# A change to a kernel

A Trainium2 kernel in raw Bass. Each change is traced through the code before it is run; then its result is given, and at the end why.

## The inputs

From the reference program:

~~~python
D_MODEL = 1024
BATCH = 1
SEQ = 512
DEPTH = 1
PLE_DIM = 256
D_MIX = D_MODEL
W_GRP = D_MIX // 4
N_HEADS_GRP = 4
HEAD_DIM = W_GRP // N_HEADS_GRP
GMLP_CHUNK = 128
RGLRU_CONV = 4
RGLRU_C = 8.0
HGRN_CHUNK = 64
POOL_WINDOWS = (2, 4, 8, 16)
D_FF = 2816
FFN_CONV = 3
EPS = 1e-6
COLS_A = 2 * W_GRP
COLS_B = 2 * W_GRP
COLS_C = 4 * W_GRP
COLS_D = W_GRP
OFF_B = COLS_A
OFF_C = OFF_B + COLS_B
OFF_D = OFF_C + COLS_C
D_PROJ = OFF_D + COLS_D
DEPTH_2 = 2
HEAD_DIM_2 = 64
ATTN_Q_HEADS = 8
ATTN_KV_HEADS = 2
ATTN_GROUP = ATTN_Q_HEADS // ATTN_KV_HEADS
ATTN_WIDTH = ATTN_Q_HEADS * HEAD_DIM_2
ATTN_KV_WIDTH = ATTN_KV_HEADS * HEAD_DIM_2
WINDOW = 128
ATTN_BLOCK = 128
RWKV_HEADS = 8
RWKV_WIDTH = RWKV_HEADS * HEAD_DIM_2
DECAY_LORA = 64
ICLR_LORA = 64
GATE_LORA = 128
RWKV_SIZES = (RWKV_WIDTH, RWKV_WIDTH, RWKV_WIDTH, DECAY_LORA, ICLR_LORA, GATE_LORA)
RWKV_COLS = sum(RWKV_SIZES)
RWKV_LN_EPS = 64e-5
RET_HEADS = 8
RET_WIDTH = RET_HEADS * HEAD_DIM_2
RET_CHUNK = 128
def setup_inputs(seed=0):
    out = dict(first_inputs(seed))
    for name, value in second_inputs(seed + 1).items():
        if name != "x":
            out[name + "_2"] = value
    return out
def setup_inputs(seed=0):
    import zlib
    import numpy as np
    out = dict(_drawn_inputs(seed))
    spreads = {}
    factors = {'a_ln_g': 8.0,
     'a_ln_b': 7.787,
     'b_ba': 8.0,
     'b_bx': 8.0,
     'c_norm_g': 5.286,
     'norm2_g': 2.71,
     'norm3_g': 26.327,
     'attn_q_norm_g_2': 8.0,
     'attn_k_norm_g_2': 8.0,
     'attn_sinks_2': 147.906,
     'rwkv_w2_2': 8.0,
     'rwkv_a0_2': 3.614,
     'rwkv_k_k_2': 7.183,
     'rwkv_k_a_2': 5.912,
     'rwkv_lnx_g_2': 6.065,
     'rwkv_lnx_b_2': 5.984,
     'norm2_g_2': 2.706}
    for name, (base, spread) in spreads.items():
        noise = np.random.default_rng([zlib.crc32(name.encode()), seed]).standard_normal(out[name].shape)
        drawn = base * np.exp(spread * noise) if base else spread * noise
        out[name] = jnp.asarray(drawn.astype(out[name].dtype))
    for name, factor in factors.items():
        out[name] = (out[name] * factor).astype(out[name].dtype)
    return out
~~~

## The kernel

This version passes the check below. Parts that the changes do not touch are left out, as marked.

~~~python
from contextlib import ExitStack
import numpy as np
import concourse.bass as bass
from concourse import mybir
F32, F32R, U32 = mybir.dt.float32, mybir.dt.float32r, mybir.dt.uint32
ACT, ALU = mybir.ActivationFunctionType, mybir.AluOpType
AX = mybir.AxisListType
P = 128
T = 512
NT = T // P
D = 1024
DC = D // P
LAYERS = 2
HD = 64
CH = 64
FFC = 2816 // P
PARTS = (8, 8, 6)
EPS = 1e-6
LN_EPS = 64e-5
DECAY = float(np.exp(-0.5))
B1_IN, X_OUT, O_PAIRS, PE_PAIRS = 9, 4, 24, 8
FFN_PAIRS = sum(PARTS) + X_OUT * len(PARTS)
B1_PAIRS = B1_IN + X_OUT + FFN_PAIRS + PE_PAIRS
RW_PAIRS, RET_PAIRS, AT_PAIRS = 7, 8, 3
LAYER_PAIRS = RW_PAIRS + RET_PAIRS + AT_PAIRS + O_PAIRS + X_OUT + FFN_PAIRS
G_N1, G_N2, G_N3, G_FIN, G_L = 0, 1, 2, 3, 4
V_MU, V_W0, V_A0, V_KK, V_KA, V_RK, V_LNG, V_LNB, V_GQ, V_GK, V_SINK = 0, 14, 18, 22, 26, 30, 34, 38, 42, 43, 44
V_N = 52
U_CW, U_CB, U_BA, U_BX, U_LAM, U_CN, U_DS, U_FW, U_FB = 0, 8, 10, 12, 14, 16, 18, 20, 20 + 3 * 2 * FFC
U_N = U_FB + 2 * FFC
def shape_constants():
# ... lines 32 to 37 left out
    c["eps"] = np.tile(np.array([EPS, LN_EPS]), (P, 1))
    half = HD // 2
# ... lines 40 to 56 left out
    lev = [(i[:, None] // (2 * m) == i[None, :] // (2 * m)) & (i[:, None] % (2 * m) < m) & (i[None, :] % (2 * m) >= m)
           for m in (1, 2, 4, 8, 16, 32, 64)]
# ... lines 59 to 61 left out
    c["reset64"] = np.tile((t % CH != 0) * 1.0, (P, 1))
    c["reset128"] = np.tile((t % P != 0) * 1.0, (P, 1))
# ... lines 64 to 71 left out
KEEP = [("ident", (P,)), ("headones", (P,)), ("ones", (P,)), ("eps", (2,)), ("gains", (9, DC)), ("vec2", (V_N,))]
FIRST = [("hgmask", (8, P)), ("reset128", (T,)), ("invcnt", (2, T)), ("causal", (P,)), ("vec1", (U_N,)),
         ("wa", (2, P)), ("wx", (2, P)), ("dw", (2, P)), ("ws", (4, P)), ("lng", (2 * P,)), ("lnb", (2 * P,)),
         ("bs", (2, P))]
RWKV = [("w2", (4, P)), ("a2", (4, P)), ("g2", (4, P)), ("rwmask", (4, P)), ("lev", (6, P)), ("reset64", (T,))]
RETAT = [("swap", (P,)), ("cos", (T,)), ("sin", (T,)), ("xi", (4, P)), ("dmat", (2, 4, P)), ("zeta", (8,)), ("cdecay", (4,)),
         ("atmask", (NT, 2 * P))]
def build(nc, dram, out):
    ctx = ExitStack()
    with ctx:
        at = [16512]
        def place(name, shape, dt=F32, offset=None):
            n = 4 * int(np.prod(shape))
            if offset is None:
                offset = at[0]
                at[0] += (n + 31) // 32 * 32
            return nc.alloc_sbuf_tensor_at(name, [P, *shape], dt, offset=offset), offset
# ... lines 89 to 97 left out
        K = {}
# ... lines 99 to 135 left out
        emb_lo, _ = place("emb_lo", (2, T), F32R, offset=emb_at + C4 // 2)
        emb, _ = place("emb", (2, T), F32, offset=emb_at + C4)
        assert emb_at + 3 * C4 // 2 <= rt_at and base + 4 * sum(int(np.prod(shape)) for _, shape in FIRST) <= emb_at
        rw = {}
        for name, shape in (("AR", (4, 2, P)), ("bon", (4, P)), ("sq", (4, P)), ("tokB", (T,)),
                            ("tokK", (T,)), ("tokV", (T,)), ("tokA", (T,)), ("W", (T,)), ("U", (T,)), ("S", (4, P)),
                            ("pc", (4, 2))):
            rw[name], _ = place("rw_" + name, shape)
        lo_at, hi_at = at[0], at[0] + 2 * C4
        for k, name in enumerate(("kp", "b", "kk", "Lr", "Lp", "Dl", "eP", "eM")):
            rw[name], _ = place("rw_" + name, (4, P), offset=lo_at + 4 * T * k)
        rw["SC"], _ = place("rw_SC", (8, 4, P), offset=lo_at)
        for k, name in enumerate(("G", "X", "Y", "TL")):
            rw[name], _ = place("rw_" + name, (8, P), offset=hi_at + 4 * T * 2 * k)
        for k, name in enumerate(("BT", "KT", "BH", "KH", "VT")):
            rw[name], _ = place("rw_" + name, (4, P), offset=hi_at + 4 * T * (2 + k))
        assert hi_at + 2 * C4 <= 229376, hi_at
        at[0] = scratch
        mixed, _ = place("mixed", (DC, T))
        ffn = {}
        for name in ("sq", "t", "act", "h"):
            ffn[name], h_at = place("ffn_" + name, (T,))
        mixer = at[0]
        for name, shape in (("pad", (2, T + 2)), ("cv", (2, T))):
            ffn[name], _ = place("ffn_" + name, shape)
# ... lines 161 to 182 left out
        acc = [ctx.enter_context(nc.psum_tensor(f"acc{s}", [P, T], F32)) for s in range(2)]
        bank = [ctx.enter_context(nc.psum_tensor(f"bank{s}", [P, T], F32)) for s in range(6)]
        def sem(name):
            return ctx.enter_context(nc.semaphore(name))
# ... lines 187 to 192 left out
        sumsq_ready, stat_ready, root_ready = sem("sumsq_ready"), sem("stat_ready"), sem("root_ready")
        xg_ready, hid_ready = sem("xg_ready"), sem("hid_ready")
        y_ready, x_in, squared = sem("y_ready"), [sem(f"x_in{c}") for c in range(DC)], sem("squared")
        h_pre, h_act = sem("h_pre"), sem("h_act")
        x_final, stored = sem("x_final"), sem("stored")
        pool_turn, act_turn, pe_turn, dve_turn = sem("pool_turn"), sem("act_turn"), sem("pe_turn"), sem("dve_turn")
        s1 = {n: sem("b1_" + n) for n in (
            "z", "vT", "iev", "act1", "vn", "wm", "sv", "conv", "ri", "sig", "la", "ea", "mlt", "scan", "hx", "hl", "lf", "lv",
            "ex", "qk", "sc", "scev", "kh", "khT", "khv", "o", "kv", "st", "on", "os", "osq", "pool", "dwy", "sqr",
            "gel", "sil")}
        s2 = {n: sem("rw_" + n) for n in (
            "z", "lora_in", "lora", "pre", "sig", "kkr", "nrm_in", "nrm", "rn", "root", "L", "exp", "opk", "ops", "tr", "tok",
            "sc", "scev", "g1", "x", "xev", "tl", "y", "yi", "xg", "xgev", "w", "wev", "ah", "ahev", "u", "uev", "sread", "st", "stev", "yo",
            "ysb", "ysum", "yc", "ysq", "yvar", "yroot", "done")}
        s3 = {n: sem("rt_" + n) for n in (
            "z", "sw", "vf", "vT", "rot", "sc", "st", "ktr", "kz", "vt", "o", "rev", "osb", "osum", "root", "silu", "done")}
        s4 = {n: sem("an_" + n) for n in (
            "sq", "ss", "root", "kn", "qc", "sc", "mx", "p", "pn", "pT", "pTe", "o", "done")}
        o_gate, o_sig = sem("o_gate"), sem("o_sig")
        load_wait = 16
        def bc(ap, n):
            return ap.unsqueeze(2).to_broadcast([ap.shape[0], ap.shape[1], n])
        def mid(ap, n):
            return ap.unsqueeze(1).to_broadcast([ap.shape[0], n, ap.shape[1]])
        def r3(ap, k):
            return ap.rearrange("p (a b) -> p a b", a=k)
        def bits(ap):
            return ap.bitcast(F32)
        def tile_of(t, a, k, n):
            return t[:, a:a + k, bass.ts(n, P)]
        block = ctx.enter_context(nc.Block())
        @block.sync
        def _(sp):
            def load(pairs, names, I0, index=None, from_pair=0):
                def one(i):
                    for s in range(2):
                        src = dram[names[s]] if index is None else dram[names[s]][index]
                        n = src.shape[-1]
                        sp.wait_ge(w_split[s], I0 + i + 1)
                        sp.sem_inc(pe_turn, 1)
                        sp.dma_start(raw[:, s, 0:n], src[i + from_pair, s] if len(src.shape) == 4 else src[i + from_pair]).then_inc(raw_in[s], 16)
                with sp.Fori(0, pairs) as i:
                    one(i)
# ... lines 236 to 239 left out
            I = 0
# ... lines 241 to 244 left out
            load(X_OUT, ("w1_out", "w1_out"), I); I += X_OUT
            for k, n in enumerate(PARTS):
                load(n, (f"w1_up{k}",) * 2, I); I += n
                load(X_OUT, (f"w1_down{k}",) * 2, I); I += X_OUT
            sp.dma_start(emb[:], dram["p"]).then_inc(first_in, 16)
            load(PE_PAIRS, ("w1_pg", "w1_pe"), I); I += PE_PAIRS
            with sp.Fori(0, LAYERS) as l:
                I = B1_PAIRS + l * LAYER_PAIRS
# ... lines 253 to 271 left out
        def _(pool):
# ... lines 273 to 287 left out
            def ffn_split(I):
                for n in PARTS:
                    split(n, (DC, DC), I); I = I + n
                    split(X_OUT, (n, n), I); I = I + X_OUT
                return I
            split(B1_IN + X_OUT, (DC, DC), 0)
            I = ffn_split(B1_IN + X_OUT)
            split(PE_PAIRS, (DC, 2), I)
            with pool.Fori(0, LAYERS) as l:
                I = B1_PAIRS + l * LAYER_PAIRS
# ... lines 298 to 302 left out
        def _(pe):
# ... lines 304 to 306 left out
            def mm(o, a, b, first, last, shared=False):
                return nc.tensor.matmul(o, a, b, start=first, stop=last, skip_group_check=shared)
# ... lines 309 to 335 left out
            def normed(pairs, I, count, stat):
                late(0, I, xg, full, xg_ready, count)
                stats(stat)
                slot(1, I, xg, full)
                slots(pairs - 1, I + 1, xg, full)
            def hid_slots(I, n, count):
                late(0, I, hid, range(n), hid_ready, count)
                slot(1, I, hid, range(n))
                slots(X_OUT - 1, I + 1, hid, range(n))
            def slots(pairs, I0, a, chunks):
                with pe.Fori(0, pairs) as i:
                    for s in range(2):
                        slot(s, I0 + i, a, chunks)
# ... lines 349 to 351 left out
            def stats(count):
                pe.wait_ge(sumsq_ready, count)
                pe.sem_inc(pe_turn, 1)
                mm(bank[5][:], K["ones"][:], sumsq[:], True, True).then_inc(stat_ready, 1)
            def feed_forward(I, hid0, xg0, stat):
                for k, n in enumerate(PARTS):
                    if k == 0:
                        normed(n, I, xg0, stat)
                    else:
                        slots(n, I, xg, full)
                    I = I + n
                    hid_slots(I, n, hid0 + sum(PARTS[:k])); I = I + X_OUT
                return I
            def head_sums(o, v):
                return mm(o, K["headones"][:], v, True, True)
# ... lines 367 to 370 left out
            def pair(i):
                for s in range(2):
                    slot(s, i, xg, full)
            def transposed(b, src):
                for n in range(NT):
                    for c in range(2):
                        last = nc.tensor.transpose(bank[b + n // 2][:, (2 * (n % 2) + c) * P:(2 * (n % 2) + c + 1) * P],
                                                   src[:, c, n * P:(n + 1) * P], K["ident"][:])
                last.then_inc(s1["vT"], 1)
# ... lines 380 to 409 left out
            for lev in range(8):
                pe.wait_ge(s1["qk"], lev + 1)
                for half in range(2):
                    if count >= 2:
                        pe.wait_ge(s1["scev"], count - 1)
                    elif count == 0:
                        pe.wait_ge(s1["gel"], 1)
                    for p in range(2):
                        for tile in range(2):
                            for j in range(2):
# ... lines 420 to 422 left out
                                last = mm(bank[2 * (count % 2) + p][:, (2 * tile + j) * P:(2 * tile + j + 1) * P],
                                          kk[r, j, sl], qq[r, j, sl], True, True)
                    last.then_inc(s1["sc"], 1)
                    count += 1
            pe.wait_ge(s1["kh"], 1)
            pe.wait_ge(s1["scev"], 16)
            for n in range(NT):
                for j in range(2):
# ... lines 431 to 437 left out
            for n in range(NT):
                if n == 1:
# ... lines 440 to 442 left out
                    last.then_inc(s1["dwy"], 1)
                pe.wait_ge(s1["st"], n + 1)
                for j in range(2):
                    sl = slice(n * P, (n + 1) * P)
# ... lines 447 to 462 left out
            I = feed_forward(B1_IN + X_OUT, 0, DC, 2)
            late(0, I, xg, full, xg_ready, 2 * DC)
            stats(3)
            slot(1, I, em, range(2))
            with pe.Fori(1, PE_PAIRS) as i:
                slot(0, I + i, xg, full)
                slot(1, I + i, em, range(2))
            stats(4)
            with pe.Fori(0, LAYERS) as l:
                I = B1_PAIRS + l * LAYER_PAIRS
# ... lines 473 to 477 left out
                with pe.Fori(0, NT) as n:
                    it, F = l * NT + n, I + 2 * n
                    def after(name, k, per=1):
                        pe.wait_ge(s2[name], it * per + k)
                        pe.sem_inc(pe_turn, 1)
# ... lines 483 to 486 left out
                    last.then_inc(s2["lora"], 1)
                    slot(0, F, xg, full)
                    slot(1, F, xg, full)
                    after("nrm_in", 1)
                    head_sums(bank[0][:], rw["sq"][:].rearrange("p a b -> p (a b)"))
                    head_sums(bank[1][:], rw["bon"][:].rearrange("p a b -> p (a b)")).then_inc(s2["nrm"], 1)
                    slot(0, F + 1, xg, full)
                    after("opk", 1)
                    for src, b in (("KH", 1), ("VT", 2), ("BH", 0)):
                        if src == "BH":
                            slot(1, F + 1, xg, full)
                            after("ops", 1)
                        for j in range(4):
                            nc.tensor.transpose(bank[b][:, j * P:(j + 1) * P], rw[src][:, j, :], K["ident"][:])
                    for j in range(4):
                        last = nc.tensor.transpose(bank[5][:, j * P:(j + 1) * P], rw["AR"][:, j, 0, :], K["ident"][:])
                    last.then_inc(s2["tr"], 1)
                    for h in range(8):
                        j, p = h // 2, h % 2
                        r = slice(p * HD, (p + 1) * HD)
                        b = bank[3 + p]
                        if h >= 2:
                            after("scev", h - 1, 8)
                        ar = rw["AR"][r, j, :, :].rearrange("p a b -> p (a b)")
                        mm(b[:, 0:2 * P], rw["BT"][r, j, :], ar, True, True)
                        mm(b[:, 2 * P:4 * P], rw["KT"][r, j, :], ar, True, True).then_inc(s2["sc"], 1)
                    after("tok", 1)
                    for h in range(8):
                        if h % 4 == 0:
                            after("g1", h // 4 + 1, 2)
                        last = nc.tensor.transpose(bank[h // 4][:, (h % 4) * P:(h % 4 + 1) * P], rw["G"][:, h, :], K["ident"][:])
                        if h % 4 == 3:
                            last.then_inc(s2["x"], 1)
                    for lev in range(1, 6):
                        after("tl", lev, 5)
                        for half in range(2):
                            if lev == 1:
                                after("xev", half + 1, 2)
                            else:
                                after("xgev", 2 * (lev - 2) + half + 1, 10)
                            for h in range(4 * half, 4 * half + 4):
                                last = mm(bank[3 + half][:, (h % 4) * P:(h % 4 + 1) * P], rw["TL"][:, h, :], rw["X"][:, h, :], True, True)
                            last.then_inc(s2["y"], 1)
                        for half in range(2):
                            after("yi", 2 * (lev - 1) + half + 1, 10)
                            for h in range(4 * half, 4 * half + 4):
                                c = slice((h % 4) * P, (h % 4 + 1) * P)
                                if lev < 5:
                                    mm(bank[half][:, c], rw["G"][:, h, :], rw["Y"][:, h, :], True, True)
                                last = mm(bank[(2, 5)[half]][:, c], rw["Y"][:, h, :], rw["G"][:, h, :], True, True)
                            last.then_inc(s2["xg"], 1)
                    for h in range(8):
                        last = mm(bank[3][:, h * HD:(h + 1) * HD], rw["SC"][:, h, 2, :], rw["tokV"][:, h * HD:(h + 1) * HD], True, True)
                    last.then_inc(s2["w"], 1)
                    after("xgev", 10, 10)
                    for h in range(8):
                        j, p = h // 2, h % 2
                        last = mm(bank[5][p * HD:(p + 1) * HD, j * P:(j + 1) * P], rw["tokA"][:, h * HD:(h + 1) * HD], rw["G"][:, h, :], True, True)
                    last.then_inc(s2["ah"], 1)
                    after("wev", 1)
                    for c in range(2):
                        cs, ub = slice(c * CH, (c + 1) * CH), bank[(4, 3)[c]]
                        for h in range(8):
                            mm(ub[cs, h * HD:(h + 1) * HD], rw["G"][:, h, cs], rw["W"][:, h * HD:(h + 1) * HD], h == 0, False, True)
                        if c == 0:
                            after("ahev", 1)
                        after("stev", c + 1, 3)
                        for j in range(4):
                            last = mm(ub[cs, j * P:(j + 1) * P], rw["bon"][:, j, cs], rw["S"][:, j, :], False, j == 3, True)
                        last.then_inc(s2["u"], 1)
                        for j in range(4):
                            last = mm(bank[0][:, j * P + c * CH:j * P + (c + 1) * CH], rw["S"][:, j, :], rw["AR"][:, j, 1, cs],
                                      c == 0 and j == 0, False, True)
                        last.then_inc(s2["sread"], 1)
                        if c == 0:
                            for h in range(8):
                                j, p = h // 2, h % 2
                                mm(bank[0][p * HD:(p + 1) * HD, j * P:(j + 1) * P], rw["tokV"][:, h * HD:(h + 1) * HD], rw["SC"][:, h, 3, :],
                                   False, False, True)
                        after("uev", c + 1, 2)
                        for j in range(4):
                            js = slice(j * P, (j + 1) * P)
                            mm(bank[1][:, js], rw["tokB"][cs, js], rw["U"][cs, js], True, False)
                            last = mm(bank[1][:, js], rw["tokK"][cs, js], rw["tokV"][cs, js], False, True)
                        last.then_inc(s2["st"], 1)
                    for h in range(8):
                        j, p = h // 2, h % 2
                        o = bank[0][p * HD:(p + 1) * HD, j * P:(j + 1) * P]
                        last = mm(o, rw["U"][:, h * HD:(h + 1) * HD], rw["SC"][:, h, 1, :], False, h == 7, True)
                    last.then_inc(s2["yo"], 1)
                    after("ysb", 1)
                    head_sums(r3(bank[2][:], 4), tile_of(z_rw, 4, 4, n)).then_inc(s2["ysum"], 1)
                    after("ysq", 1)
                    head_sums(bank[5][:], rw["U"][:]).then_inc(s2["yvar"], 1)
                I = I + RET_PAIRS
                for i in range(AT_PAIRS):
                    slot(0, I + i, xg, full)
                    if i > 0:
                        pe.wait_ge(s4["sq"], AT_PAIRS * l + i)
# ... lines 586 to 588 left out
                        last.then_inc(s4["ss"], 1)
                    slot(1, I + i, xg, full)
                I = I + AT_PAIRS
                pe.wait_ge(s4["sq"], AT_PAIRS * l + AT_PAIRS)
                pe.sem_inc(pe_turn, 1)
                head_sums(bank[4][:], an["sq"][:, 4, :])
                for n in range(NT):
                    last = nc.tensor.transpose(bank[5][:, n * P:(n + 1) * P], z_at[:, 5, n * P:(n + 1) * P], K["ident"][:])
                last.then_inc(s4["ss"], 1)
                pe.wait_ge(s4["root"], AT_PAIRS * l + 2)
# ... lines 599 to 603 left out
                with pe.Fori(0, NT) as n:
                    it, F = l * NT + n, I + 2 * n
                    def after(name, k, per=1):
                        pe.wait_ge(s3[name], it * per + k)
                        pe.sem_inc(pe_turn, 1)
# ... lines 609 to 624 left out
                    for j in range(4):
                        last = nc.tensor.transpose(bank[4][:, j * P:(j + 1) * P], rt["kr"][:, j, :], K["ident"][:])
                    last.then_inc(s3["sc"], 1)
                    slot(1, F, y1, four)
                    after("kz", 1)
# ... lines 630 to 645 left out
                I = I + 2 * NT
                pe.wait_ge(s3["rev"], 2 * (l * NT + NT))
                pe.sem_inc(pe_turn, 1)
                with pe.Fori(0, NT) as n:
                    it, F = l * NT + n, I + 2 * n
                    def after(name, k, per=1):
                        pe.wait_ge(s4[name], it * per + k)
                        pe.sem_inc(pe_turn, 1)
                    after("qc", 1)
                    for p in range(2):
                        r = slice(p * HD, (p + 1) * HD)
                        for j in range(4):
                            last = mm(bank[2 * p + j // 2][:, (j % 2) * 2 * P:(j % 2 + 1) * 2 * P], an["q"][r, j, :],
                                      an["kw"][r, j // 2, :], True, True)
                        last.then_inc(s4["sc"], 1)
                    slot(0, F, xg, full)
                    pe.wait_ge(s3["done"], l * NT + NT)
# ... lines 663 to 681 left out
                I = I + 2 * NT
# ... lines 683 to 687 left out
                I = I + DC
# ... lines 689 to 692 left out
        def _(dve):
# ... lines 694 to 696 left out
            def tt(o, a, b, op=ALU.mult):
                return v.tensor_tensor(o, a, b, op)
            def done(s, I):
                dve.wait_ge(slot_done[s], I + 2)
            def splitted(hi, lo, src):
                v.tensor_copy(hi, src)
                dve.drain()
                return tt(lo, src, bits(hi), ALU.subtract)
            def norm_chunk(j, gain):
                v.tensor_scalar(ffn["t"][:], x[:, j, :], gain, None, ALU.mult)
                tt(ffn["sq"][:], x[:, j, :], x[:, j, :])
                dve.drain()
                v.tensor_copy(xg_hi[:, j, :], ffn["t"][:])
                tt(sumsq[:], sumsq[:], ffn["sq"][:], ALU.add)
                dve.drain()
                tt(xg_lo[:, j, :], ffn["t"][:], bits(xg_hi[:, j, :]), ALU.subtract).then_inc(xg_ready, 1)
            def gain_of(g, j):
                return K["gains"][:, g, bass.ds(j, 1)]
            def norm_end(count_root):
                dve.drain()
                dve.sem_inc(sumsq_ready, 1)
                dve.wait_ge(root_ready, count_root)
                dve.sem_inc(dve_turn, 1)
# ... lines 720 to 733 left out
            def scaled(s, I, dst):
                done(s, I)
                return tt(dst, acc[s][:], rstd[:])
            def hidden(j, gate, val):
                tt(ffn["h"][:], gate, val)
                dve.drain()
                splitted(hid_hi[:, j, :], hid_lo[:, j, :], ffn["h"][:]).then_inc(hid_ready, 1)
# ... lines 741 to 755 left out
            def ms(ap, val=0.0):
                return v.memset(ap, val)
# ... lines 758 to 773 left out
            def take(i, dst):
                for s in range(2):
                    scaled(s, i, dst[:, s, :]).then_inc(acc_free[s], 1)
                dve.drain()
                dve.sem_inc(s1["z"], 1)
# ... lines 779 to 783 left out
            def col(k):
                return vec[:, k:k + 1]
# ... lines 786 to 893 left out
            def decays(lev):
                m, e = 1 << lev, m1[("ta", "tf")[lev % 2]]
                for j in range(2):
                    lj = lf[:, j, :].rearrange("p (b m) -> p b m", m=2 * m)
                    tt(e[:, j, :].rearrange("p (b m) -> p b m", m=2 * m), lj, lj[:, :, m - 1:m].to_broadcast([P, T // (2 * m), 2 * m]), ALU.subtract)
                dve.drain()
                v.scalar_tensor_tensor(e[:], e[:], -1.0, e[:], ALU.mult, ALU.min)
                dve.drain()
                dve.sem_inc(s1["ex"], 1)
            def decayed(lev):
                m, e, k = 1 << lev, m1[("ta", "tf")[lev % 2]], lev % 2
                for second, dst, src in ((1, ("tb", "tg")[k], z[:, 6:8, :]), (0, ("tc", "th")[k], m1["te"][:])):
                    o, a, b = m1[dst][:], e[:], src
                    if lev >= 2:
                        o, a, b = (t.rearrange("p j (b s m) -> p (j b) s m", s=2, m=m)[:, :, second, :] for t in (o, a, b))
                    tt(o, a, b)
                dve.drain()
            def chosen(lev):
                for half in range(2):
                    dve.wait_ge(s1["sc"], 2 * lev + half + 1)
                    for p in range(2):
                        v.copy_predicated(att[:, half, p], mid(K["hgmask"][:, lev, :], 4), r3(bank[2 * half + p][:], 4))
                    dve.drain()
                    dve.sem_inc(s1["scev"], 1)
# ... lines 918 to 952 left out
            dve.sem_inc(s1["st"], 1)
# ... lines 954 to 959 left out
            def double(dst, src, w, rows, j):
                tt(dst[rows, j, 16:16 + T], src[rows, j, 16:16 + T], src[rows, j, 16 - w:16 - w + T], ALU.add)
            top, low, both = slice(0, HD), slice(HD, P), slice(0, P)
            A, B = m1["td"], pads
# ... lines 964 to 990 left out
                    dve.sem_inc(s1["st"], 1)
# ... lines 992 to 1048 left out
            def embedding_gate(j):
                scaled(0, I + j, ffn["t"][:]).then_inc(acc_free[0], 1)
                dve.drain()
                dve.sem_inc(h_pre, 1)
            def embedding(j):
                dve.wait_ge(h_act, FFC + j + 1)
                done(1, I + j)
                tt(ffn["h"][:], acc[1][:], ffn["act"][:]).then_inc(acc_free[1], 1)
                dve.drain()
            def finished(j):
                tt(x[:, j, :], x[:, j, :], ffn["h"][:], ALU.add)
                dve.drain()
                tt(ffn["sq"][:], x[:, j, :], x[:, j, :])
                dve.drain()
                v.tensor_scalar(x[:, j, :], x[:, j, :], gain_of(G_FIN, j), None, ALU.mult)
                tt(sumsq[:], sumsq[:], ffn["sq"][:], ALU.add)
                dve.drain()
                tt(ffn["sq"][:], x[:, j, :], x[:, j, :])
                v.tensor_scalar(mixed[:, j, :], x[:, j, :], gain_of(G_L, j), None, ALU.mult)
                dve.drain()
                tt(sumsq_fin, sumsq_fin, ffn["sq"][:], ALU.add)
# ... lines 1070 to 1093 left out
            def pcol(k, n=4):
                return vec2[:, k:k + n]
            with dve.Fori(0, LAYERS) as l:
                I = B1_PAIRS + l * LAYER_PAIRS
# ... lines 1098 to 1105 left out
                def shifted(i, s, j):
                    scaled(s, I + i, hz[:, s, 1:T + 1]).then_inc(acc_free[s], 1)
                    dve.drain()
                    tt(dz[:], hz[:, s, 0:T], hz[:, s, 1:T + 1], ALU.subtract)
                    dve.drain()
                    v.scalar_tensor_tensor(z_rw[:, bass.ds(j, 1), :].rearrange("p a b -> p (a b)"), dz[:], vec2[:, bass.ds(V_MU + j, 1)],
                                           hz[:, s, 1:T + 1], ALU.mult, ALU.add)
                    dve.drain()
# ... lines 1114 to 1119 left out
                I = I + RW_PAIRS
# ... lines 1121 to 1124 left out
                def after(name, it, k, per=1):
                    dve.wait_ge(s2[name], it * per + k)
                def say(name, k=1):
                    dve.drain()
                    dve.sem_inc(s2[name], k)
                def normalised(n):
                    after("yroot", l * NT + n, 1)
                    yv = tile_of(z_rw, 4, 4, n)
                    tt(yv, yv, r3(rw["U"][:], 4))
                def gated(n):
                    yv = tile_of(z_rw, 4, 4, n)
                    tt(yv, yv, bc(pcol(V_LNG), P))
                    dve.drain()
                    tt(yv, yv, bc(pcol(V_LNB), P), ALU.add)
                    dve.drain()
                    tt(yv, yv, tile_of(z_rw, 0, 4, n), ALU.add)
                    dve.drain()
                    tt(yv, yv, tile_of(z_rw, 8, 4, n))
                    dve.drain()
                    splitted(tile_of(y1_hi, 0, 4, n), tile_of(y1_lo, 0, 4, n), yv)
                    say("done")
                def rwkv_tile(n, before):
                    it, F = l * NT + n, I + 2 * n
                    def take(s, k):
                        scaled(s, F + k, z_rt[:, bass.ds(4 * n + 2 * k + s, 1), :].rearrange("p a b -> p (a b)")).then_inc(acc_free[s], 1)
# ... lines 1150 to 1156 left out
                    tt(rw["b"][:], r3(bank[1][:], 4), bc(pcol(V_A0), P), ALU.add)
                    say("pre")
                    if before is not None:
                        normalised(before)
# ... lines 1161 to 1166 left out
                    tt(rw["Dl"][:].rearrange("p a (c t) -> p (a c) t", c=2), lr[:, :, CH - 1:CH].to_broadcast([P, 8, CH]), lr, ALU.subtract)
                    say("L")
                    v.scalar_tensor_tensor(rw["kp"][:], rw["b"][:], -1.0, bc(pcol(V_KA), P), ALU.add, ALU.mult)
                    dve.drain()
# ... lines 1171 to 1174 left out
                    tt(rw["bon"][:], rw["bon"][:], bc(pcol(V_RK), P))
                    say("nrm_in")
                    take(0, 0)
                    take(1, 0)
                    after("nrm", it, 1)
                    v.tensor_scalar(rw["sq"][:], r3(bank[0][:], 4), 1e-24, None, ALU.max)
                    say("rn")
                    after("exp", it, 1)
                    tt(rw["AR"][:, :, 1, :], zr, rw["eP"][:])
# ... lines 1184 to 1188 left out
                    v.tensor_copy(zv, r3(bank[2][:], 4))
                    say("opk")
                    tt(rw["KT"][:], rw["kp"][:], rw["eM"][:])
                    v.tensor_copy(rw["pc"][:], rw["eP"][:].rearrange("p a (c t) -> p a c t", c=2)[:, :, :, CH - 1])
# ... lines 1193 to 1199 left out
                    tt(rw["BT"][:], rw["b"][:], rw["eM"][:])
                    say("ops")
                    take(0, 1)
                    take(1, 1)
                    tl = rw["SC"][:, :, 0, :]
                    for h in range(8):
                        after("sc", it, h + 1, 8)
                        tt(rw["SC"][:, h], r3(bank[3 + h % 2][:], 4), K["rwmask"][:])
                        say("scev")
                        if h % 4 == 3:
                            half = slice(h - 3, h + 1)
                            tt(rw["G"][:, half], tl[:, half], mid(K["lev"][:, 0, :], 4))
                            dve.drain()
                            tt(rw["G"][:, half], rw["G"][:, half], mid(K["ident"][:], 4), ALU.add)
                            say("g1")
                    after("tr", it, 1)
                    for lev in range(1, 6):
                        if lev > 1:
                            after("y", it, 2 * (lev - 1), 10)
                        tt(rw["TL"][:], tl, mid(K["lev"][:, lev, :], 8))
                        say("tl")
                        for half in range(2):
                            after("y", it, 2 * (lev - 1) + half + 1, 10)
                            tt(rw["Y"][:, 4 * half:4 * half + 4], r3(bank[3 + half][:], 4), mid(K["ident"][:], 4), ALU.add)
                            say("yi")
                    if before is not None:
                        gated(before)
                    for c in range(2):
                        after("sread", it, c + 1, 2)
                        tt(rw["S"][:], rw["S"][:], bc(rw["pc"][:, :, c], P))
                        dve.drain()
                        after("st", it, c + 1, 2)
                        for p in range(2):
                            r = slice(p * HD, (p + 1) * HD)
                            tt(rw["S"][r, :, r], rw["S"][r, :, r], r3(bank[1][r, :], 4)[:, :, r], ALU.add)
                        say("stev")
                    after("yo", it, 1)
                    dve.sem_inc(dve_turn, 1)
                    v.tensor_copy(zk, r3(bank[0][:], 4))
                    say("ysb")
                    after("ysum", it, 1)
                    v.scalar_tensor_tensor(zk, r3(bank[2][:], 4), -1.0 / HD, zk, ALU.mult, ALU.add)
                    dve.drain()
                    tt(r3(rw["U"][:], 4), zk, zk)
                    say("ysq")
                rwkv_tile(0, None)
                with dve.Fori(1, NT) as n:
# ... lines 1247 to 1250 left out
                I = I + RET_PAIRS
                ms(an["k"][:, :, 0:P])
                def normalise_queries(i):
                    dve.wait_ge(s4["root"], AT_PAIRS * l + i + 1)
                    for c in (2 * i, 2 * i + 1):
                        v.scalar_tensor_tensor(z_at[:, c, :], z_at[:, c, :], pcol(V_GQ, 1), an["rs"][:, c, :], ALU.mult, ALU.mult)
# ... lines 1257 to 1267 left out
                I = I + AT_PAIRS
                def gate(i, first):
                    scaled(0, first + i, ffn["t"][:]).then_inc(acc_free[0], 1)
                    dve.drain()
                    dve.sem_inc(o_gate, 1)
                def branch(i, first, dst):
                    dve.wait_ge(o_sig, l * O_PAIRS + i + 1)
                    done(1, first + i)
                    tt(dst, acc[1][:], ffn["act"][:]).then_inc(acc_free[1], 1)
                    dve.drain()
                O = I
# ... lines 1279 to 1282 left out
                with dve.Fori(0, NT) as n:
                    it = l * NT + n
                    def after(name, k, per=1):
                        dve.wait_ge(s3[name], it * per + k)
                    def say(name, k=1):
                        dve.drain()
                        dve.sem_inc(s3[name], k)
# ... lines 1290 to 1338 left out
                with dve.Fori(0, NT) as n:
                    it = l * NT + n
                    def after(name, k, per=1):
                        dve.wait_ge(s4[name], it * per + k)
                    def add_branch(k):
                        j = 2 * n + k
                        branch(DC + j, O, ffn["sq"][:])
                        tt(mixed[:, j, :], mixed[:, j, :], ffn["sq"][:], ALU.add)
                        dve.drain()
                    def say(name, k=1):
                        dve.drain()
                        dve.sem_inc(s4[name], k)
# ... lines 1351 to 1392 left out
                I = I + O_PAIRS
# ... lines 1394 to 1401 left out
        def _(act):
            def fn(o, i, f, **kw):
                return nc.scalar.activation(o, i, f, **kw)
            def rsqrt(o, sums, n, eps=None):
                if eps is None:
                    fn(o, sums, ACT.Ln)
                else:
                    fn(o, sums, ACT.Ln, scale=1.0 / n, bias=K["eps"][:, eps:eps + 1])
                act.drain()
                return fn(o, o, ACT.Exp, scale=-0.5)
            def log_table():
                fn(junk[:], K["eps"][:, 0:1], ACT.Ln)
            def roots(count):
                act.wait_ge(stat_ready, count)
                act.sem_inc(act_turn, 1)
                rsqrt(rstd[:], bank[5][:], D, 0).then_inc(root_ready, 1)
            def gates(n, pre0, f, src="t"):
                with act.Fori(0, n) as i:
                    act.wait_ge(h_pre, pre0 + i + 1)
                    act.sem_inc(act_turn, 1)
                    fn(ffn["act"][:], ffn["t"][:] if src == "t" else ffn["cv"][:, 0, :], f).then_inc(h_act, 1)
# ... lines 1423 to 1467 left out
            for b in range(2):
                last = fn(z[:, 16 + b, :], bank[4 + b][:], ACT.Copy)
            last.then_inc(s1["iev"], 1)
            act.wait_ge(s1["z"], 8)
# ... lines 1472 to 1488 left out
            with act.Fori(0, LAYERS) as l:
# ... lines 1490 to 1494 left out
                with act.Fori(0, NT) as n:
                    it = l * NT + n
                    def after(name, k, per=1):
                        act.wait_ge(s2[name], it * per + k)
                        act.sem_inc(act_turn, 1)
# ... lines 1500 to 1503 left out
                    fn(rw["eP"][:], rw["Lr"][:], ACT.Exp, scale=-DECAY)
                    fn(rw["eM"][:], rw["Lr"][:], ACT.Exp, scale=DECAY)
                    fn(rw["Lp"][:], rw["Lp"][:], ACT.Exp, scale=-DECAY)
                    fn(rw["Dl"][:], rw["Dl"][:], ACT.Exp, scale=-DECAY).then_inc(s2["exp"], 1)
                    log_table()
                    after("rn", 1)
                    rsqrt(rw["sq"][:], rw["sq"][:], 1).then_inc(s2["root"], 1)
                    after("tr", 1)
                    fn(rw["tokB"][:], bank[0][:], ACT.Copy)
                    fn(rw["tokK"][:], bank[1][:], ACT.Copy)
                    fn(rw["tokV"][:], bank[2][:], ACT.Copy)
                    fn(rw["tokA"][:], bank[5][:], ACT.Copy).then_inc(s2["tok"], 1)
                    for half in range(2):
                        after("x", half + 1, 2)
                        fn(rw["X"][:, 4 * half:4 * half + 4], r3(bank[half][:], 4), ACT.Copy).then_inc(s2["xev"], 1)
                    for lev in range(1, 6):
                        for half in range(2):
                            after("xg", 2 * (lev - 1) + half + 1, 10)
                            if lev < 5:
                                fn(rw["X"][:, 4 * half:4 * half + 4], r3(bank[half][:], 4), ACT.Copy)
                            fn(rw["G"][:, 4 * half:4 * half + 4], r3(bank[(2, 5)[half]][:], 4), ACT.Copy).then_inc(s2["xgev"], 1)
                    after("w", 1)
                    fn(rw["W"][:], bank[3][:], ACT.Copy).then_inc(s2["wev"], 1)
                    after("ah", 1)
                    fn(rw["bon"][:], r3(bank[5][:], 4), ACT.Copy).then_inc(s2["ahev"], 1)
                    for c in range(2):
                        cs = slice(c * CH, (c + 1) * CH)
                        after("u", c + 1, 2)
                        fn(rw["U"][cs, :], bank[(4, 3)[c]][cs, :], ACT.Copy).then_inc(s2["uev"], 1)
                    log_table()
                    after("yvar", 1)
                    rsqrt(rw["U"][:], bank[5][:], HD, 1).then_inc(s2["yroot"], 1)
                def gate_sigmoid(i):
                    act.wait_ge(o_gate, l * O_PAIRS + i + 1)
                    act.sem_inc(act_turn, 1)
                    fn(ffn["act"][:], ffn["t"][:], ACT.Sigmoid).then_inc(o_sig, 1)
                def root_of(count, pairs):
                    act.wait_ge(s4["ss"], AT_PAIRS * l + count)
                    act.sem_inc(act_turn, 1)
                    for o, b in pairs:
                        fn(o, bank[b][:], ACT.Ln, scale=1.0 / HD, bias=K["eps"][:, 0:1])
                    act.drain()
                    for o, b in pairs:
                        last = fn(o, o, ACT.Exp, scale=-0.5)
                    return last
                for i in range(2):
                    root_of(i + 1, [(an["rs"][:, c, :], c) for c in (2 * i, 2 * i + 1)]).then_inc(s4["root"], 1)
                root_of(3, [(an["k"][:, 0, P:], 4)])
                fn(z_at[:, 5, :], bank[5][:], ACT.Copy).then_inc(s4["root"], 1)
                act.wait_ge(s3["z"], l + 1)
                act.sem_inc(act_turn, 1)
                with act.Fori(0, NT) as n:
                    it = l * NT + n
                    def after(name, k, per=1):
                        act.wait_ge(s3[name], it * per + k)
                        act.sem_inc(act_turn, 1)
                    after("rev", 1, 2)
                    fn(rt["o"][:], tile_of(z_rt, 12, 4, n), ACT.Copy).then_inc(s3["vf"], 1)
                    fn(rt["gs"][:], tile_of(z_rt, 8, 4, n), ACT.Silu).then_inc(s3["silu"], 1)
                    after("vT", 1)
                    fn(rt["vt"][:], bank[5][:], ACT.Copy).then_inc(s3["vt"], 1)
                    gate_sigmoid(2 * n)
                    after("osum", 1)
# ... lines 1567 to 1569 left out
                    for kv in range(2):
                        r, q, at_n = slice(kv * HD, (kv + 1) * HD), slice((1 - kv) * HD, (2 - kv) * HD), bass.ds(n * P + P, P)
                        fn(an["k"][q, kv, at_n], an["k"][r, kv, at_n], ACT.Copy)
                    gate_sigmoid(2 * n + 1)
                act.drain()
                with act.Fori(0, NT) as n:
                    it = l * NT + n
                    def after(name, k, per=1):
                        act.wait_ge(s4[name], it * per + k)
                        act.sem_inc(act_turn, 1)
                    fn(an["kw"][:], an["k"][:, :, bass.ds(n * P, 2 * P)], ACT.Copy)
                    fn(an["q"][:], tile_of(z_at, 0, 4, n), ACT.Copy).then_inc(s4["qc"], 1)
                    for p in range(2):
                        after("mx", p + 1, 2)
# ... lines 1584 to 1600 left out
def slots(w, order=None):
    k, n = w.shape[0] // P, w.shape[1] // P
    s = w.reshape(k, P, n, P).transpose(2, 1, 0, 3)
    if order is not None:
        s = s[np.asarray(order)]
    return np.ascontiguousarray(s).reshape(-1, 2, P, k * P)
def columns(v):
    return np.ascontiguousarray(v.reshape(-1, P).T)
def per_head(v):
    return np.concatenate([v, v]).reshape(P, 1)
def block_diagonal(w):
    o = np.zeros((P, 2, P), w.dtype)
    for h in range(4):
        p = slice((h % 2) * HD, (h % 2 + 1) * HD)
        o[p, h // 2, p] = w[h]
    return o
# ... lines 1617 to 1628 left out
    both = [c for j in range(FFC) for c in (j, FFC + j)]
    def ffn(name, up, down):
        pairs, at = slots(up, both), 0
        for k, n in enumerate(PARTS):
            d[f"{name}_up{k}"] = np.ascontiguousarray(pairs[at:at + n])
            d[f"{name}_down{k}"] = slots(down[at * P:(at + n) * P])
            at += n
# ... lines 1636 to 1649 left out
    def keep(name, v):
        per_layer.setdefault(name, []).append(v)
# ... lines 1652 to 1654 left out
        def take(order):
            return s[np.asarray(order)].reshape(-1, 2, P, DC * P)
# ... lines 1657 to 1680 left out
def kernel(**inputs):
    import concourse.bacc as bacc
    from concourse.bass_utils import run_bass_kernel_spmd
    nc = bacc.Bacc("TRN2", target_bir_lowering=False, num_devices=1)
    arrays, dram = {}, {}
    for name, v in lay_out({k: np.asarray(v) for k, v in inputs.items()}).items():
        arrays["in_" + name] = v
        dram[name] = nc.dram_tensor("in_" + name, v.shape, mybir.dt.from_np(v.dtype), kind="ExternalInput").ap()
    out = nc.dram_tensor("out_x", (DC, P, T), F32, kind="ExternalOutput").ap()
    build(nc, dram, out)
    r = run_bass_kernel_spmd(nc, [arrays], core_ids=[0])
    return np.ascontiguousarray(r.results[0]["out_x"].reshape(D, T).T).reshape(1, T, D)
~~~

## The check

Each version is built for the chip and then run in the instruction-level simulator with its race detector on. The run must end, and the outputs must be finite and agree with the reference within bounds. A version can fail by a data race, a semaphore race, a deadlock, NaN or inf, wrong values, a read of memory that it has not written, or a refusal by the build. The simulator fills memory that was never written with NaN and refuses most reads of bytes that still belong to an earlier tile. The race detector takes semaphore waits and drains, with what follows from them, as order. Queue order serves between TensorE's matmuls and transposes, except in the row-tile case below; on another engine it does not order a compute instruction's write after an earlier compute instruction's read, whatever the distance. It also counts as data races, when nothing orders them, two engines on one PSUM bank and 32-partition quadrant, reads included; two matmuls from different row tiles of one tiling mode into one bank and quadrant; and two Pool instructions in which different Q7 cores both read or both write the same 16 partitions, the cores being counted from each operand's start partition. A wait on an engine's compute instruction covers its earlier compute instructions. Most reads of SBUF or PSUM bytes last written under another tensor's name are refused, padding included.

## Change 1, to the kernel above

~~~diff
--- before.py
+++ after.py
@@ -145,7 +145,7 @@
         for k, name in enumerate(("kp", "b", "kk", "Lr", "Lp", "Dl", "eP", "eM")):
             rw[name], _ = place("rw_" + name, (4, P), offset=lo_at + 4 * T * k)
         rw["SC"], _ = place("rw_SC", (8, 4, P), offset=lo_at)
-        for k, name in enumerate(("G", "X", "Y", "TL")):
+        for k, name in enumerate(("G", "Y", "X", "TL")):
             rw[name], _ = place("rw_" + name, (8, P), offset=hi_at + 4 * T * 2 * k)
         for k, name in enumerate(("BT", "KT", "BH", "KH", "VT")):
             rw[name], _ = place("rw_" + name, (4, P), offset=hi_at + 4 * T * (2 + k))
@@ -202,7 +202,7 @@
             "gel", "sil")}
         s2 = {n: sem("rw_" + n) for n in (
             "z", "lora_in", "lora", "pre", "sig", "kkr", "nrm_in", "nrm", "rn", "root", "L", "exp", "opk", "ops", "tr", "tok",
-            "sc", "scev", "g1", "x", "xev", "tl", "y", "yi", "xg", "xgev", "w", "wev", "ah", "ahev", "u", "uev", "sread", "st", "stev", "yo",
+            "sc", "scev", "g1", "tl", "y", "yi", "g", "gev", "xt", "w", "wev", "ah", "ahev", "u", "uev", "sread", "st", "stev", "yo",
             "ysb", "ysum", "yc", "ysq", "yvar", "yroot", "done")}
         s3 = {n: sem("rt_" + n) for n in (
             "z", "sw", "vf", "vT", "rot", "sc", "st", "ktr", "kz", "vt", "o", "rev", "osb", "osum", "root", "silu", "done")}
@@ -510,35 +510,29 @@
                         ar = rw["AR"][r, j, :, :].rearrange("p a b -> p (a b)")
                         mm(b[:, 0:2 * P], rw["BT"][r, j, :], ar, True, True)
                         mm(b[:, 2 * P:4 * P], rw["KT"][r, j, :], ar, True, True).then_inc(s2["sc"], 1)
-                    after("tok", 1)
-                    for h in range(8):
-                        if h % 4 == 0:
-                            after("g1", h // 4 + 1, 2)
-                        last = nc.tensor.transpose(bank[h // 4][:, (h % 4) * P:(h % 4 + 1) * P], rw["G"][:, h, :], K["ident"][:])
-                        if h % 4 == 3:
-                            last.then_inc(s2["x"], 1)
                     for lev in range(1, 6):
                         after("tl", lev, 5)
                         for half in range(2):
                             if lev == 1:
-                                after("xev", half + 1, 2)
+                                after("g1", half + 1, 2)
                             else:
-                                after("xgev", 2 * (lev - 2) + half + 1, 10)
+                                after("xt", 2 * (lev - 2) + half + 1, 8)
                             for h in range(4 * half, 4 * half + 4):
                                 last = mm(bank[3 + half][:, (h % 4) * P:(h % 4 + 1) * P], rw["TL"][:, h, :], rw["X"][:, h, :], True, True)
                             last.then_inc(s2["y"], 1)
+                        if lev == 1:
+                            after("tok", 1)
                         for half in range(2):
+                            if lev > 1:
+                                after("gev", 2 * (lev - 2) + half + 1, 10)
                             after("yi", 2 * (lev - 1) + half + 1, 10)
                             for h in range(4 * half, 4 * half + 4):
-                                c = slice((h % 4) * P, (h % 4 + 1) * P)
-                                if lev < 5:
-                                    mm(bank[half][:, c], rw["G"][:, h, :], rw["Y"][:, h, :], True, True)
-                                last = mm(bank[(2, 5)[half]][:, c], rw["Y"][:, h, :], rw["G"][:, h, :], True, True)
-                            last.then_inc(s2["xg"], 1)
+                                last = mm(bank[(2, 5)[half]][:, (h % 4) * P:(h % 4 + 1) * P], rw["Y"][:, h, :], rw["G"][:, h, :], True, True)
+                            last.then_inc(s2["g"], 1)
                     for h in range(8):
                         last = mm(bank[3][:, h * HD:(h + 1) * HD], rw["SC"][:, h, 2, :], rw["tokV"][:, h * HD:(h + 1) * HD], True, True)
                     last.then_inc(s2["w"], 1)
-                    after("xgev", 10, 10)
+                    after("gev", 10, 10)
                     for h in range(8):
                         j, p = h // 2, h % 2
                         last = mm(bank[5][p * HD:(p + 1) * HD, j * P:(j + 1) * P], rw["tokA"][:, h * HD:(h + 1) * HD], rw["G"][:, h, :], True, True)
@@ -1211,17 +1205,28 @@
                             tt(rw["G"][:, half], tl[:, half], mid(K["lev"][:, 0, :], 4))
                             dve.drain()
                             tt(rw["G"][:, half], rw["G"][:, half], mid(K["ident"][:], 4), ALU.add)
+                            dve.drain()
+                            if h == 3:
+                                after("tr", it, 1)
+                                dve.sem_inc(dve_turn, 1)
+                            v.transpose(rw["X"][:, half].rearrange("p a b -> p (a b)"), rw["G"][:, half].rearrange("p a b -> p (a b)"))
                             say("g1")
-                    after("tr", it, 1)
-                    for lev in range(1, 6):
-                        if lev > 1:
-                            after("y", it, 2 * (lev - 1), 10)
+                    def blocks(lev):
                         tt(rw["TL"][:], tl, mid(K["lev"][:, lev, :], 8))
                         say("tl")
+                    blocks(1)
+                    for lev in range(1, 6):
                         for half in range(2):
                             after("y", it, 2 * (lev - 1) + half + 1, 10)
                             tt(rw["Y"][:, 4 * half:4 * half + 4], r3(bank[3 + half][:], 4), mid(K["ident"][:], 4), ALU.add)
                             say("yi")
+                        if lev < 5:
+                            blocks(lev + 1)
+                            for half in range(2):
+                                after("g", it, 2 * (lev - 1) + half + 1, 10)
+                                dve.sem_inc(dve_turn, 1)
+                                v.transpose(rw["X"][:, 4 * half:4 * half + 4].rearrange("p a b -> p (a b)"), bank[(2, 5)[half]][:])
+                                say("xt")
                     if before is not None:
                         gated(before)
                     for c in range(2):
@@ -1513,15 +1518,10 @@
                     fn(rw["tokK"][:], bank[1][:], ACT.Copy)
                     fn(rw["tokV"][:], bank[2][:], ACT.Copy)
                     fn(rw["tokA"][:], bank[5][:], ACT.Copy).then_inc(s2["tok"], 1)
-                    for half in range(2):
-                        after("x", half + 1, 2)
-                        fn(rw["X"][:, 4 * half:4 * half + 4], r3(bank[half][:], 4), ACT.Copy).then_inc(s2["xev"], 1)
                     for lev in range(1, 6):
                         for half in range(2):
-                            after("xg", 2 * (lev - 1) + half + 1, 10)
-                            if lev < 5:
-                                fn(rw["X"][:, 4 * half:4 * half + 4], r3(bank[half][:], 4), ACT.Copy)
-                            fn(rw["G"][:, 4 * half:4 * half + 4], r3(bank[(2, 5)[half]][:], 4), ACT.Copy).then_inc(s2["xgev"], 1)
+                            after("g", 2 * (lev - 1) + half + 1, 10)
+                            fn(rw["G"][:, 4 * half:4 * half + 4], r3(bank[(2, 5)[half]][:], 4), ACT.Copy).then_inc(s2["gev"], 1)
                     after("w", 1)
                     fn(rw["W"][:], bank[3][:], ACT.Copy).then_inc(s2["wev"], 1)
                     after("ah", 1)
~~~

### Trace

1. Hunks in order.
 - Placement: the tuple becomes `("G", "Y", "X", "TL")`, so with the unit 4*T bytes G is at hi_at+0..1, Y at 2..3, X at 4..5, TL at 6..7. BT, KT, BH, KH, VT stay at 2, 3, 4, 5, 6.
 - Semaphores: `x`, `xev`, `xg`, `xgev` go; `g`, `gev`, `xt` come.
 - PE: the TensorE transposes of G into banks 0 and 1 go. Level matmuls wait `g1` or `xt` (8 per tile). `tok` is awaited at level 1. The `bank[half]` product for X goes, and the product into `bank[(2, 5)[half]]` signals `g`.
 - DVE: `v.transpose` from G into X in the score loop, with the `tr` wait moved to h == 3. `blocks(lev)` makes TL. For lev < 5 there is a `v.transpose` from `bank[(2, 5)[half]]` into X, then `say("xt")`.
 - ACT: the copies into X go; the copy of bank 2/5 into G waits `g` and signals `gev`.

2. Does a Vector transpose give G transposed? The Trainium skill's VectorE page says it transposes each 32×32 block independently, not the whole 128×128. The masks come from m in (1, 2, 4, 8, 16, 32, 64), and `lev` keeps six. G after level 0 has blocks of 2, then 4, 8, 16, and 32 after level 4 (m = 16). X is last used at level 5, made from G after level 4. Every nonzero lies in a diagonal 32×32 block, and everything outside is an exact zero made by masks and products with zero. In each [128, 128] slice the 32-wide blocks align with columns h*128. The block transposes therefore equal the full transpose. The 64-wide blocks after level 5 are not transposed, because of `if lev < 5`. The values close.

3. Are the transpose operands legal? Input and output are [128, 512] F32, both dimensions multiples of 32, VectorE may read PSUM, and there is only one PSUM input. The output is in SBUF. The skill does not state anything against a PSUM source for this instruction; its table gives SBUF as the output side. No refusal follows from the printed lines.

4. Overlays. X at units 4..5 covers BH and KH, which PE reads in the transposes before `last.then_inc(s2["tr"], 1)`. DVE runs `after("tr", it, 1)` at h == 3, before its first X write, which closes it. Y at units 2..3 covers BT and KT, read by the score matmuls. DVE writes Y after `y` 1, an increment PE makes after all eight score pairs. TL at 6..7 covers VT, read before `tr`; `blocks(1)` follows the `tr` wait. Each new name is written before it is read: X half 0 before `g1` 1 and X half 1 before `g1` 2.

5. Can the `tr` wait deadlock? PE issues the `tr` transposes before the score matmuls and needs `ops` for them, which DVE says before the score loop. At h == 3 DVE has already met `sc` = 4. It closes.

6. Level 1, tile 0. PE waits `tl` 1, which DVE says after all eight `scev`, so banks 3 and 4 are free of the score reads. `g1` 1 and 2 are met. Matmuls write bank 3, `y` = 1, then bank 4, `y` = 2. DVE reads each into Y and says `yi` 1, 2. PE then waits `tok` 1, after ACT has read banks 0, 1, 2 and 5 into the token buffers, so overwriting banks 2 and 5 is ordered against ACT. The writes signal `g` = 1 and `g` = 2. ACT takes G half 0 over after `g` 1; PE's reads of that half are done, and DVE's earlier reads of G came before `g1`.

7. Who reads bank 2 after `g` = 1? ACT runs
`after("g", 2 * (lev - 1) + half + 1, 10)` and then `fn(rw["G"][:, 0:4], bank[2])`. DVE, after `blocks(2)`, runs `after("g", it, 1, 10)`, `dve.sem_inc(dve_turn, 1)` and `v.transpose(rw["X"]..., bank[(2, 5)[half]][:])`. Are these two reads ordered? ACT signals `gev`; the only waits on `gev` are on PE. DVE signals `xt`; the only waits on `xt` are on PE. Nothing between the two reads makes DVE wait for ACT or the reverse. `dve_turn` is incremented after the wait, and no printed ACT line in the level loop waits on it: ACT's `after` waits only `s2[name]` and increments `act_turn`. DVE's extra work in `blocks(2)` is a delay and not an order.

8. Does a pair of reads count? The Trainium skill's PSUM page says that ScalarE and VectorE reads on one bank × quadrant collide too, with bad data, and the check counts them as a data race. Both reads span all 128 partitions of bank 2, so all four quadrants overlap. The fault holds.

9. Bank 5, half 1, level 1: ACT waits `g` 2, DVE waits `g` 2 after `say("xt")`. The structure is the same and unordered. DVE's half-0 read of bank 2 may also meet ACT's half-0 read late; different banks would be harmless, the same bank is not. Middle level 3: both wait `g` 5 and `g` 6, the same pair. Level 5: DVE reads no bank 2/5, so only ACT is there. Eight read pairs per tile are unordered. In the old code ACT alone read banks 0, 1, 2 and 5 in this loop, while DVE read 3 and 4.

10. Remaining counts. `g` gives 10 per tile with waits up to 10; `gev` 10 per tile, with PE waiting `2*(lev-2)+half+1` and finally 10; `xt` 8 per tile, with lev = 5 waiting 7 and 8. `y` and `yi` stay at 10. At level 2 PE overwrites bank 2 after `gev` 1 (ACT's read) and `yi` 3, which DVE says after both level-1 transposes, so writes against both readers are ordered. TL for level 2 is written after `y` 2, which covers PE's level-1 reads. Y for level 2 follows `g` 2, which covers PE's reads of Y. X half 0 is rewritten after `g` 1, behind the `y` matmuls that read it.

11. Tail. Bank 3 for `w` follows `yi` 9, DVE's last read of it. Bank 5 for `ah` follows `gev` 10. Banks 0 and 1 are last read before `tok`, awaited at level 1, so the later state matmuls may write them. No deadlock and no semaphore race appears. Parts of rwkv_tile are left out, but the two readers in question and the waits next to them are printed.

12. Forecast. Values, overlays and counts hold. The fault met first is at level 1, half 0, tile 0: ScalarE's copy and VectorE's transpose both read bank 2, gated only by the same `g` increment. It does not depend on the schedule, since a detector working from semaphore order finds no path between the two reads. A data race is expected.

Verdict before the run: it fails with a data race (chance of passing: 4 in 100).

### Result

The version failed with a data race.

~~~text
PsumBankConflict: PSUM bank conflict (core 0): DVE READ(bank2) and the earlier Activation READ(bank2) both use PSUM bank 4, partitions 0-31, and nothing orders them: the earlier instruction is Activation instruction #100 and engine DVE is only synchronized with Activation instructions through #99.
Prior Instruction I-8144 : ACT Activation out=[dt.float32@rw_G_136_set:[[1024, 128], [1, 512]]] in=[dt.float32@bank2_set:[[512, 128], [1, 512]], 0, 1, 0] func=ActivationFunctionType.Copy  update:S[rw_gev]++1
Current Instruction I-6667 : DVE StreamTranspose out=[dt.float32@rw_X_138_set:[[1024, 128], [1, 512]]] in=[dt.float32@bank2_set:[[512, 128], [1, 512]]] 
~~~

## Trying a fix

Steps 7 and 8 found this. The DVE StreamTranspose of `bank2` (I-6667) meets Activation's copy into `rw_G` (I-8144, #100), and DVE is synchronized only through #99. Waiting for `gev`, which that copy increments, orders both halves at every level.

~~~diff
--- before.py
+++ after.py
@@ -1224,5 +1224,5 @@
                             blocks(lev + 1)
                             for half in range(2):
-                                after("g", it, 2 * (lev - 1) + half + 1, 10)
+                                after("gev", it, 2 * (lev - 1) + half + 1, 10)
                                 dve.sem_inc(dve_turn, 1)
                                 v.transpose(rw["X"][:, 4 * half:4 * half + 4].rearrange("p a b -> p (a b)"), bank[(2, 5)[half]][:])
~~~

The matching `gev` count follows ACT's read of the bank, and ACT reached it through `g`, so TensorE's write is covered too. ACT's next read of that bank needs a later `g`, behind `yi` and both transposes. The counts stay at 10 per tile, and ACT waits for no later DVE step, so no cycle forms. The remaining risk is a hidden fault in the left-out lines or in the 32×32 transpose values. Chance of passing: 88 in 100.

The patched version passed the check.

The run confirms that the `gev` wait orders the two readers, and the check found no second fault; it was not on a chip. The patch cures the fault and keeps the whole change. It gives up the overlap of ACT's copy with DVE's transpose of one half. ACT waiting for `xt` before its copy at levels 1 to 4 would be another place.

## Why change 1 failed

The rule that decides is that two engines may not use one PSUM bank and quadrant unordered, reads included; it stands in the check and in the Trainium skill's PSUM page. Before the change ACT alone evacuated these banks in the level loop, so its wait on PE was enough.

A chip is exposed too: the PSUM page measured ScalarE-read with VectorE-read collisions, giving status 1004 and mostly wrong data. This kernel on a chip: not run.

The trace in hindsight. The forecast was right. Steps 7 and 8 decided it and hold.

Recounted: eight read pairs per tile (levels 1 to 4, two halves), `yi` 3 after both level-1 transposes, `xt` waits 7 and 8 at level 5, and final waits at 10 all agree with the code.

Step 3's question of a PSUM source is settled for the build and the simulator: the patched version passed with `v.transpose` still reading `bank[(2, 5)[half]]`. On a chip: not run. Step 2's block argument took the six `lev` masks from the printed shape and m list, their storing line being left out. The passing run supports it.

To carry over. When a change gives a PSUM bank and quadrant a second reader on another engine, check that the two reads are ordered with each other and not merely both behind the producer's semaphore.
